# A change to a kernel

A Trainium2 kernel in raw Bass. Each change is traced through the code before it is run; then its result is given, and at the end why.

## The inputs

From the reference program:

~~~python
D_MODEL = 1024
BATCH = 1
SEQ = 128
DEPTH = 2
DEC_BATCH = 1
DEC_SEQ = 512
PAST_LEN = 128
GRID_W = 64
EPS = 1e-6
N_MOD = 6
SSD_HEADDIM = 64
SSD_HEADS = D_MODEL // SSD_HEADDIM
SSD_INNER = SSD_HEADS * SSD_HEADDIM
SSD_GROUPS = 2
SSD_STATE = 128
SSD_CONV_W = 3
SSD_CHUNK = 128
SSD_XBC = SSD_INNER + 2 * SSD_GROUPS * SSD_STATE
SC_WIDTH = D_MODEL
SC_CONV_W = 3
MIX0_IN = SSD_INNER + SSD_XBC + 2 * SSD_HEADS + 3 * SC_WIDTH
MIX0_OUT = SSD_INNER + SC_WIDTH
NA_HEAD_DIM = 64
NA_HEADS = D_MODEL // NA_HEAD_DIM
NA_INNER = NA_HEADS * NA_HEAD_DIM
NA_KH = 8
NA_KW = 16
Q_BLOCK = 128
D_FF = ((8 * D_MODEL // 3 + 255) // 256) * 256
FFN_CONV_W = 3
N_SSD_LAYERS = (DEPTH + 1) // 2
N_NA_LAYERS = DEPTH // 2
kernel_name = 'hybrid_ssd_conv_natten_prefix_dit_step'
~~~

The reference program's inputs, by name, type and shape:

~~~text
x_prompt: float32 [1, 128, 1024]
x_sample: float32 [1, 512, 1024]
state_ssd: float32 [1, 1, 2, 16, 64, 128]
cache_k: float32 [1, 1, 128, 16, 64]
cache_v: float32 [1, 1, 128, 16, 64]
c: float32 [1, 1024]
c_ctx: float32 [1024]
ada_w: float32 [2, 1024, 6144]
ada_b: float32 [2, 6144]
norm_mix_g: float32 [2, 1024]
norm_ffn_g: float32 [2, 1024]
ssd_w_in: float32 [1, 1024, 5664]
ssd_conv_w: float32 [1, 3, 1536]
ssd_conv_b: float32 [1, 1536]
ssd_dt_bias: float32 [1, 2, 16]
ssd_a_log: float32 [1, 2, 16]
ssd_d: float32 [1, 2, 16]
ssd_norm_g: float32 [1, 1024]
sc_conv_w: float32 [1, 3, 1024]
mix0_w_out: float32 [1, 2048, 1024]
na_w_qkv: float32 [1, 1024, 3072]
na_rpb: float32 [1, 16, 15, 31]
na_w_out: float32 [1, 1024, 1024]
ffn_w_gate: float32 [2, 1024, 2816]
ffn_w_up: float32 [2, 1024, 2816]
ffn_conv_w: float32 [2, 3, 2816]
ffn_w_down: float32 [2, 2816, 1024]
final_norm_g: float32 [1024]
~~~

## The kernel

This version passes the check below. Parts that the changes do not touch are left out, as marked.

~~~python
from contextlib import ExitStack, contextmanager
import concourse.bass as bass
from concourse import mybir
F32 = mybir.dt.float32
F32R = mybir.dt.float32r
I32 = mybir.dt.int32
ALU = mybir.AluOpType
ACT = mybir.ActivationFunctionType
P = 128
D = 1024
C = D // P
NCTX, NLAT = 128, 512
PAD = 4
LAT0 = NCTX + PAD
T = LAT0 + NLAT
HALF = T // 2
NB0 = HALF - LAT0
HEADS, HD, NS = 16, 64, 128
GROUPS = 2
LC = NLAT // P
# ... lines 21 to 23 left out
ROWS = NLAT // GRID_W
# ... lines 25 to 34 left out
KINDS = 5
K_DA, K_SUM, K_DT, K_END, K_DEC = range(KINDS)
# ... lines 37 to 66 left out
U_BG = U_DT + 2 * HEADS
# ... lines 68 to 75 left out
class Steps:
    def __init__(self, eng, sem):
        self.eng, self.sem, self.base, self.n = eng, sem, 0, 0
    def did(self, ins):
        ins.then_inc(self.sem, 1)
        self.n += 1
    def wait(self):
        self.eng.wait_ge(self.sem, self.base + self.n)
    def then_wait(self, ins):
        self.did(ins)
        self.wait()
# ... lines 87 to 92 left out
            assert self.n == per, f"steps per iteration: {self.n}"
        self.base, self.n = start + count * per, 0
def trunk(nc, x_prompt, x_sample, state_ssd, cache_k, cache_v, c, c_ctx, ada_w, ada_b, norm_mix_g, norm_ffn_g,
          ssd_w_in, ssd_conv_w, ssd_conv_b, ssd_dt_bias, ssd_a_log, ssd_d, ssd_norm_g, sc_conv_w, mix0_w_out,
          na_w_qkv, na_rpb, na_w_out, ffn_w_gate, ffn_w_up, ffn_conv_w, ffn_w_down, final_norm_g,
          y_prompt, y_sample, new_state, new_k, new_v):
    x_dram = nc.dram_tensor("x_spill", [P, C * T], F32, kind="Internal").ap()
    tab_dram = nc.dram_tensor("bias_table", [HEADS, DR * TABW], F32, kind="Internal").ap()
    with ExitStack() as ctx:
        def sb(name, shape, dt=F32):
            return ctx.enter_context(nc.sbuf_tensor(name, shape, dt))
        def sem(name):
            return ctx.enter_context(nc.semaphore(name))
        raw = sb("raw", [P, RAW, C * P])
        w_hi = sb("w_hi", [P, RING, C * P], F32R)
        first_lo_at = -(-nc.sbuf_base // 32) * 32
        w_lo = sb("w_lo", [P, RING, C * P], F32R)
        assert nc.sbuf_base == first_lo_at + RING * C * P * 4, (nc.sbuf_base, first_lo_at)
        act_hi = sb("act_hi", [P, C * T], F32R)
        outs_at = -(-nc.sbuf_base // 32) * 32
        act_lo = sb("act_lo", [P, C * T], F32R)
        assert nc.sbuf_base == outs_at + C * T * 4, (nc.sbuf_base, outs_at)
        ident = sb("ident", [P, P])
        ones = sb("ones", [P, P])
        eps = sb("eps", [P, 2])
        zeros = sb("zeros", [P, C * PAD])
        tri = sb("tri", [P, 4, P])
        par = sb("par", [P, 4 * P])
        halfw = sb("halfw", [P, 48])
# ... lines 122 to 127 stand in the diff
        dskip = sb("dskip", [P, C])
        dld = sb("dld", [P, 2, HEADS])
        qi = sb("qi", [P, 1 + SPAN], I32)
        qf = sb("qf", [P, 4 + 3 * SPAN])
        masks = sb("masks", [P, 3, SPAN])
        dtb = sb("dtb", [P, 2, 2 * HEADS])
        at_base = -(-nc.sbuf_base // 32) * 32
        arena_bytes = nc.sbuf_top - at_base
        def at(name, off, shape, dt=F32):
            n = 4
            for s in shape[1:]:
                n *= s
            assert off + n <= arena_bytes, (name, off + n, arena_bytes)
            return nc.alloc_sbuf_tensor_at(name, shape, dt, offset=at_base + off)
        CT = C * T * 4
        X0 = 2 * CT + 4 * T * 4
        x = at("x", X0, [P, C * T])
        AFTER = X0 + CT
        ROW = 2592
        tok = at("tok", 0, [P, NC, D])
        prow = at("prow", 5 * D * 4, [P, 4, P])
        tabr = at("tabr", 5 * D * 4 + 2048, [HEADS, DR, DC])
        tab = at("tab", 5 * D * 4 + 2048 + 1888, [HEADS, DR, TABW])
        rms = at("rms", AFTER, [P, T])
        rinv = at("rinv", AFTER + ROW, [P, T])
        nt = at("nt", AFTER + 2 * ROW, [P, 2, T])
        nx = at("nx", AFTER + 4 * ROW, [P, C - OWN, T])
        N0 = 108032
        acc = at("acc", N0, [P, T])
        sq = at("sq", N0 + ROW, [P, T])
        arow = at("arow", N0 + ROW, [4, ADA_N])
        frow = at("frow", 0, [2, 2 * D])
        first_at = [2 * CT, AFTER + 4 * ROW, AFTER + 4 * ROW + 8192, AFTER + 4 * ROW + 16384,
                    (arena_bytes - ADA * C * P * 4) // 32 * 32]
        first = [at(f"first{n}", o, [P, C, 2 * P]) for n, o in enumerate(first_at)]
        first += [nc.alloc_sbuf_tensor_at(f"first{5 + n}", [P, C, 2 * P], F32, offset=first_lo_at + n * 2 * C * P * 4) for n in range(2)]
# ... lines 164 to 166 left out
        yb_lo = at("yb_lo", CT, [P, C * T], F32R)
        bc = at("bc", 2 * CT, [P, 4, T])
        o = [X0]
        def mix(name, shape, dt=F32):
            n = 4
            for s in shape[1:]:
                n *= s
            t = at(name, o[0], shape, dt)
            o[0] += (n + 31) // 32 * 32
            return t
        ada = at("ada", (arena_bytes - ADA * C * P * 4) // 32 * 32, [P, ADA, C * P])
        mbuf = mix("mbuf", [P, 5, NLAT])
        cs = mix("cs", [P, 4, NLAT])
        xdw = mix("xdw", [P, 4, NC, P])
        hin = mix("hin", [P, 2, LC, P])
        gm = mix("gm", [P, 2, NC * P])
        btok = mix("btok", [P, NC, NS])
        h0 = mix("h0", [P, 2, NS])
        xsj = mix("xsj", [P, T])
        zs = mix("zs", [P, T])
        cgs = mix("cgs", [P, T])
        gpad = mix("gpad", [P, T + 2])
# ... lines 189 to 194 stand in the diff
        dtt = at("dtt", CT + 13312, [P, 6, NC * 32])
        dtrow = at("dtrow", CT + 17152, [2 * HEADS, T])
        f_hi = at("f_hi", 0, [P, FA * T], F32R)
        f_lo = at("f_lo", AFTER, [P, FA * T], F32R)
        fg = [at("fg0", FA * T * 4, [P, T + 2]), at("fg1", FA * T * 4 + ROW, [P, T + 2])]
        ft = [at("ft0", FA * T * 4 + 2 * ROW, [P, T]), at("ft1", FA * T * 4 + 3 * ROW, [P, T])]
        fe = [at("fe0", FA * T * 4 + 4 * ROW, [P, T]), at("fe1", FA * T * 4 + 5 * ROW, [P, T])]
        fa = [at("fa0", FA * T * 4 + 6 * ROW, [P, T]), at("fa1", AFTER + FA * T * 4, [P, T])]
        TQ = NLAT + NCTX
        kt = at("kt", 0, [P, C * TQ])
        qt = at("qt", C * TQ * 4, [P, C * TQ])
        vwin = at("vwin", 2 * C * TQ * 4, [P, 8 * P])
        sbf = at("sbf", 2 * C * TQ * 4, [P, 2, 384])
        kct = at("kct", 2 * C * TQ * 4 + 2 * TQ * 4, [P, C * P])
        ao = [X0]
        def na(name, shape, dt=F32):
            n = 4
            for s in shape[1:]:
                n *= s
            t = at(name, ao[0], shape, dt)
            ao[0] += (n + 31) // 32 * 32
            return t
# ... lines 217 to 230 left out
        outs = nc.alloc_sbuf_tensor_at("outs", [P, NC, D], F32, offset=outs_at)
        gx = at("gx", N0 + 2 * ROW, [P, 2, T])
        root_t = at("root_t", N0 + 4 * ROW, [P, NC, 2])
        rinv_t = at("rinv_t", N0 + 4 * ROW + 64, [P, NC, 2])
        ps = ctx.enter_context(nc.psum_tensor("ps", [P, 8, 512], F32))
        S = {n: sem(n) for n in (
# ... lines 237 to 243 left out
            "group_ready prep_ready xtok_ready xtok_taken ctok_ready ctok_taken rows_ready rows_exp seg_ready "
# ... lines 245 to 270 left out
        def rows(dram, k0, k1, col):
            return dram.rearrange("(k p) n -> p k n", p=P)[:, k0:k1, bass.ds(col, P)]
# ... lines 273 to 276 left out
        def _(sp):
# ... lines 278 to 308 left out
            sp.dma_start(wdt[:], w_in.rearrange("(k p) n -> p k n", p=P)[:, :, U_DT:U_DT + 2 * HEADS]
                         ).then_inc(S["wdt_loaded"], 16)
            all_partitions = [[0, P], [1, 2 * HEADS]]
            for n, v in enumerate((ssd_dt_bias, ssd_a_log)):
                sp.dma_start(dtb[:, n, :], bass.AP(tensor=v.tensor, offset=0, ap=all_partitions)
                             ).then_inc(S["dskip_loaded"], 16)
            sp.dma_start(dld[:].rearrange("p a h -> p (a h)"), bass.AP(tensor=ssd_d.tensor, offset=0, ap=all_partitions)
# ... lines 316 to 340 left out
            def ada_rows(lay, col, k):
                wide = MODS * D
                return bass.AP(tensor=ada_w.tensor, offset=col + (lay * D + 2 * k * P) * wide, ap=[[wide, P], [P * wide, 2], [1, ADA_N]])
# ... lines 344 to 348 left out
            def state_of(j):
                return bass.AP(tensor=state_ssd.tensor, offset=j * (P * NS), ap=[[NS, P], [HEADS * HD * NS, 2], [1, NS]])
# ... lines 351 to 358 left out
            for lay, j0, j1, sec0 in ((0, 1, MODS - 2, 2), (1, MODS - 2, C, 2 - MODS)):
                with sp.Fori(j0, j1) as j:
# ... lines 361 to 392 left out
            def windows_of(h):
                return [bass.AP(tensor=tab_dram.tensor, offset=h * (DR * TABW) + r * TABW, ap=[[1, QW], [TABW, ROWS], [1, 48]])
# ... lines 395 to 428 left out
        def _(pool):
            st = Steps(pool, S["pool"])
            g = nc.gpsimd
            st.did(g.memset(ident[:], 0.0))
            st.did(g.memset(ones[:], 1.0))
            st.did(g.memset(eps[:], EPS))
            st.did(g.memset(zeros[:], 0.0))
            st.did(g.memset(tri[:], 1.0))
            st.wait()
            g.affine_select(out=ident[:], in_=ident[:], compare_op=ALU.not_equal, fill=1.0, base=0, pattern=[[-1, P]], channel_multiplier=1)
            for n, (op, sign) in enumerate(((ALU.is_ge, 1), (ALU.is_ge, -1), (ALU.is_gt, 1), (ALU.is_gt, -1))):
                last = g.affine_select(out=tri[:, n, :], in_=tri[:, n, :], compare_op=op, fill=0.0, base=0,
# ... lines 441 to 444 left out
            def low(b, i, s):
                pool.wait_ge(S["high_split"], b + s + 1 + 4 * i)
                g.tensor_tensor(w_lo[:, s], raw[:, s % RAW], w_hi[:, s], ALU.subtract).then_inc(S["low_split"], 1)
            def ring_low(slot, base, ring, i, t):
                pool.wait_ge(S["high_split"], base + t + 1 + len(ring) * i)
                g.tensor_tensor(w_lo[:, t % RING], slot[0], w_hi[:, t % RING], ALU.subtract).then_inc(S["low_split"], 1)
# ... lines 451 to 483 left out
            with pool.Fori(0, C) as i:
                for hh in range(2):
                    pool.wait_ge(S[f"win_loaded{hh}"], 128 * i + 128)
                    pool.wait_ge(S["bias_used"], 2 * i + hh + 1)
                    for t in range(3):
                        dst = bias[:, hh, t, 0:256].rearrange("p (k r c) -> p k r c", k=2, r=ROWS)
                        w = win[:, hh, :, TSTART[t]:TSTART[t] + SPAN].rearrange("p r (k c) -> p k r c", k=2)
                        m = masks[:, t, :].rearrange("p (k c) -> p k c", k=2).unsqueeze(2).broadcast_to([P, 2, ROWS, QW])
                        last = g.tensor_tensor(dst, w, m, ALU.add)
# ... lines 493 to 500 left out
        def chunk_of(buf, k, cols=slice(0, T)):
            return buf[:, k * T + cols.start:k * T + cols.stop]
        @block.tensor
        def _(pe):
            t = nc.tensor
            def half_slot(tset, s, ks, src_hi, src_lo, first, last, k0=0, before=None):
                for k in ks:
# ... lines 508 to 511 left out
                    for h in range(2):
                        cols = slice(h * HALF, h * HALF + HALF)
# ... lines 514 to 516 left out
                    for h in range(2):
                        cols = slice(h * HALF, h * HALF + HALF)
# ... lines 519 to 531 left out
            def norm_stats(n):
                bank = 2 if n == 0 else 6
# ... lines 534 to 536 left out
                for b in range(2):
                    mm = t.matmul(ps[:, bank + b, 0:HALF], ones[:], acc[:, b * HALF:b * HALF + HALF], start=True, stop=True)
# ... lines 539 to 541 left out
            def ada_tile(bank, base, per, i, slot, n):
                pe.wait_ge(S["low_split"], base + slot + 1 + per * i)
                for k in range(2):
                    for w, last in ((w_hi, False), (w_lo, True)):
                        mm = t.matmul(ps[0:4, bank, :], csil_r[:, 2 * n + k, :], w[:, slot % RING, k * ADA_N:k * ADA_N + ADA_N],
                                       start=(n == 0 and k == 0 and not last), stop=(n == 3 and k == 1 and last))
                mm.then_inc(S["slot_used"], 1)
            def ada_columns(bank, col):
                for n in range(ADA_N // P):
                    mm = t.matmul(ps[:, bank, col + 2 * n:col + 2 * n + 2], arow[:, n * P:n * P + P], sel[:], start=True, stop=True)
# ... lines 552 to 554 left out
            for n, r in enumerate((112, 120, 3 * FC, 3 * FC)):
                mm = t.transpose(ps[:, 4, n * P:n * P + r], prow[0:r, n, :], ident[0:r, 0:r])
# ... lines 557 to 559 left out
            for s in range(C):
                if s >= 2:
                    pe.wait_ge(S["x_copied"], s - 1)
                for n in range(LC):
                    t.transpose(ps[:, 5 + s % 2, n * P:n * P + P], tok[:, n, s * P:s * P + P], ident[:])
                t.transpose(ps[:, s % 2, 0:P], tok[:, LC, s * P:s * P + P], ident[:]).then_inc(S["x_transposed"], 1)
            FIRST_BANKS = [7, 4, 0, 1]
            def first_columns(n):
                pe.wait_ge(S["first_copied"], n + 1)
                for q in range(4 * n, 4 * n + 4):
                    mm = t.matmul(ps[:, 5, 2 * q:2 * q + 2], frow[:, q * P:q * P + P], ident[0:2, 0:2], start=True, stop=True)
# ... lines 571 to 585 left out
            for k in range(C):
                pe.wait_ge(S["act_ready"], k + 1)
                for h in range(2):
                    out, cols = ps[0:2 * HEADS, 5 + h, 0:HALF], slice(h * HALF, h * HALF + HALF)
# ... lines 590 to 596 left out
            for n in range(NC):
                c0 = LAT0 + n * P if n < LC else 0
                mm = t.transpose(ps[:, 5, n * 32:n * 32 + 32], dtrow[:, c0:c0 + P], ident[0:2 * HEADS, 0:2 * HEADS])
            mm.then_inc(S["dt_summed"], 1)
            for s in range(1, 4):
                whole_tile(SLOT_IN, 0, s, 0, 4, s)
            pe.wait_ge(S["sc_ready"], 1)
            for n in range(NC):
                f, bwd = sc[:, n, K_DA, 0:HEADS], sc[:, n, K_DA, HEADS:2 * HEADS]
                for q, (lhs, rhs) in enumerate(((tri[:, 0, :], f), (tri[:, 1, :], bwd), (tri[:, 3, :], f), (tri[:, 2, :], bwd))):
                    t.matmul(ps[:, 6, n * 96 + q * HEADS:n * 96 + q * HEADS + HEADS], lhs, rhs, start=True, stop=True)
                mm = t.matmul(ps[:, 6, n * 96 + 64:n * 96 + 96], ones[:], sc[:, n, K_DA, :], start=True, stop=True)
            mm.then_inc(S["sums_ready"], 1)
            def group_scores(g):
                for n in range(NC):
                    c0 = LAT0 + n * P if n < LC else 0
                    bank, off = (5, n * P) if n < LC else (7, 0)
                    t.matmul(ps[:, bank, off:off + P], bc[:, g, c0:c0 + P], bc[:, 2 + g, c0:c0 + P], start=True, stop=True)
                    bank = 6 if n < LC else 4
                    mm = t.transpose(ps[:, bank, off:off + P], bc[:, g, c0:c0 + P], ident[:])
                mm.then_inc(S["group_summed"], 1)
            for s in range(4):
                whole_tile(SLOT_IN + 4, 0, s, 4, 4, s)
# ... lines 620 to 633 stand in the diff
                def gemm_half(s, h, i=i):
                    if h == 0:
                        pe.wait_ge(S["low_split"], base + MAIN[s] + 1 + len(MIX_RING) * i)
                        tile_free(TILE_MIX + 4 * j0, 4, i, s)
                    mm = half_slot(s % 2, MAIN[s] % RING, range(4 * h, 4 * h + 4), act_hi, act_lo, h == 0, h == 1)
                    if h == 1:
                        mm.then_inc(S["slot_used"], 1)
                def section(n):
                    if n == 4:
                        pe.wait_ge(S["row_copied"], 2 * (j0 + i) + 1)
                    t_slot = [t for t, kind in enumerate(MIX_RING) if kind == "a"][n]
                    ada_tile(7, base, len(MIX_RING), i, t_slot, n % 4)
                def bank5_free(n):
                    pe.wait_ge(S["seg_ready"], 5 * (j0 + i) + n)
                if i is None:
                    gemm_half(0, 0, 0)
                    return
                pe.wait_ge(S["prep_ready"], j0 + i + 1)
# ... lines 652 to 663 stand in the diff
                t.transpose(ps[:, 4, P:2 * P], h0[:, 0, :], ident[:])
# ... lines 665 to 671 stand in the diff
                mm.then_inc(S["hf_ready"], 1)
                gemm_half(1, 1)
# ... lines 674 to 680 stand in the diff
                mm.then_inc(S["hb_ready"], 1)
                gemm_half(2, 0)
                bank5_free(4)
                for h in range(2):
                    for r in range(2):
                        lhs = col[:, LC * KINDS + K_DA, r, h:h + 1].broadcast_to([P, P])
                        mm = t.matmul(ps[:, 5, (2 * h + r) * P:(2 * h + r + 1) * P], lhs, tri[:, r, :], start=True, stop=True)
                mm.then_inc(S["rows_ready"], 1)
                gemm_half(2, 1)
                def outputs(h):
                    pe.wait_ge(S["m_ready"], 3 * (j0 + i) + h + 1)
                    if h == 0:
                        pe.wait_ge(S["hb_taken"], j0 + i + 1)
                    hc = slice(64 * h, 64 * h + 64)
                    for n in range(LC):
                        out, cols = ps[64 * h:64 * h + 64, 6, n * P:n * P + P], slice(n * P, n * P + P)
                        for r in range(2):
                            t.matmul(out, xdw[:, r, n, hc], mbuf[:, 2 * h + r, cols], start=(r == 0), stop=False)
                        for r in range(2):
                            mm = t.matmul(out, hin[:, r, n, hc], cs[:, 2 * h + r, cols], start=False, stop=(r == 1))
                    return mm
                section(4)
# ... lines 703 to 709 left out
                pe.wait_ge(S["row_copied"], 2 * (j0 + i) + 2)
                ada_columns(4, 3 * P + 2 * ADA_N // P)
                pe.wait_ge(S["m_ready"], 3 * (j0 + i) + 3)
# ... lines 713 to 784 left out
            def turn_out(i, k):
# ... lines 786 to 788 left out
                for n in range(LC):
                    t.transpose(ps[:, 4 + k, n * P:n * P + P], gx[:, k, LAT0 + n * P:LAT0 + n * P + P], ident[:])
                t.transpose(ps[:, 6 + k, 0:P], gx[:, k, 0:NCTX], ident[:]).then_inc(S["gx_turned"], 1)
# ... lines 792 to 794 left out
            def v_windows(i, s):
                pe.wait_ge(S["v_windowed"], 4 * i + s + 1)
                pe.wait_ge(S["v_taken"], 4 * i + s + 1)
                bank = 4 + 2 * (s % 2)
                for w in range(8):
                    mm = t.transpose(ps[:, bank + w // 4, (w % 4) * P:(w % 4) * P + P], vwin[:, w * P:w * P + P], ident[:])
# ... lines 801 to 809 left out
            for n in range(C):
                mm = t.transpose(ps[:, 4 + n // 4, (n % 4) * P:(n % 4) * P + P], kc[:, n * P:n * P + P], ident[:])
# ... lines 812 to 819 left out
            def scores(i, u):
# ... lines 821 to 825 left out
                if b < LC:
                    src = kt[:, bass.ds(i * TQ + WIN[b], NLAT - GRID_W + SPAN)]
                    grid = bass.AP(tensor=src.tensor, offset=src.offset, ap=[src.ap[0], [QW, 2], [GRID_W, ROWS], [1, QW]])
                    t.matmul(ps[:, u % 2, 0:256], q, grid, start=True, stop=True)
                    mm = t.matmul(ps[:, u % 2, 256:384], q, kct[:, bass.ds(i * P, P)], start=True, stop=True)
                else:
                    mm = t.matmul(ps[:, u % 2, 256:384], q, kt[:, bass.ds(i * TQ + NLAT, NCTX)], start=True, stop=True)
                mm.then_inc(S["scores_ready"], 1)
            def turn(i, u):
                pe.wait_ge(S["probs_ready"], 10 * i + u + 3)
                pe.wait_ge(S["pt_copied"], 10 * i + u + 1)
                for k in range(3) if u % NC < LC else [2]:
                    mm = t.transpose(ps[:, 2 + u % 2, k * P:k * P + P], pbf[:, u % 2, k * P:k * P + P], ident[:])
# ... lines 839 to 852 left out
            def turn_outputs(i):
                pe.wait_ge(S["o_taken"], 2 * i + 4)
                pe.wait_ge(S["o_low"], i + 1)
                for n in range(LC):
                    t.transpose(ps[:, 6, n * P:n * P + P], ot[:, n, :], ident[:])
                t.transpose(ps[:, 7, P:2 * P], kx[:], ident[:])
                t.transpose(ps[:, 7, 0:P], ot[:, LC, :], ident[:]).then_inc(S["o_transposed"], 1)
# ... lines 860 to 895 left out
        def _(act):
# ... lines 897 to 909 left out
            def root(n):
                bank = 2 if n == 0 else 6
                a(eps[:, 1:2], eps[:, 0:1], ACT.Sqrt)
                act.wait_ge(S["squares_summed"], n + 1)
                a(F(rms[:]), ps[:, bank:bank + 2, 0:HALF], ACT.Sqrt, scale=1.0 / D, bias=eps[:, 0:1]).then_inc(S["rms_ready"], 1)
# ... lines 915 to 922 left out
            def normed_all(n, shift):
# ... lines 924 to 927 left out
                for q in range(C - OWN):
# ... lines 929 to 933 left out
                    st.then_wait(ins)
# ... lines 935 to 947 left out
            def copy_row(bank, used_at, squared):
                act.wait_ge(S["slot_used"], used_at)
                act.wait_ge(S["squares_used"], squared)
                a(arow[:], ps[0:4, bank, :], ACT.Copy).then_inc(S["row_copied"], 1)
# ... lines 952 to 957 left out
            for n, bank in enumerate((7, 4, 0, 1)):
# ... lines 959 to 961 left out
                a(frow[:, n * 4 * P:(n + 1) * 4 * P], ps[0:2, bank, :], ACT.Copy).then_inc(S["first_copied"], 1)
# ... lines 963 to 986 left out
            a(F(dtrow[:]), ps[0:2 * HEADS, 5:7, 0:HALF], ACT.Copy).then_inc(S["dtrow_ready"], 1)
# ... lines 988 to 994 left out
            a(sc[:, :, K_END, :], sums_ps[:, :, 32:64], ACT.Exp)
            a(sc[:, :, K_DEC, :], sums_ps[:, :, 64:96], ACT.Exp).then_inc(S["sums_exp"], 1)
# ... lines 997 to 999 left out
            for g in range(GROUPS):
                j0 = (C // GROUPS) * g
                with act.Fori(0, C // GROUPS) as i:
                    j = j0 + i
# ... lines 1004 to 1009 left out
                    def rows_exp(u):
                        act.wait_ge(S["rows_ready"], 5 * (j0 + i) + u + 1)
                        a(cs[:, u, :], ps[:, 5, :], ACT.Exp).then_inc(S["rows_exp"], 1)
                    def seg_exp(u):
                        act.wait_ge(S["seg_ready"], 5 * (j0 + i) + u + 1)
                        a(mbuf[:, u, :], mbuf[:, u, :], ACT.Exp).then_inc(S["seg_exp"], 1)
                    act.wait_ge(S["prep_ready"], j0 + i + 1)
# ... lines 1017 to 1034 left out
                    act.wait_ge(S["tile_free0"], (TILE_MIX + 4 * j0) // 2 + 2 + 2 * i)
                    splits(10)
                    a(cgs[:], gpad[:, 1:T + 1], ACT.Copy, scale=par[:, bass.ds(R_SCW + C + j0 + i, 1)]).then_inc(S["conv_scaled"], 1)
# ... lines 1038 to 1041 left out
                    act.wait_ge(S["cstate_taken"], j0 + i + 1)
                    for r in range(2):
                        act.dma_start(new_state[0, 0, r].rearrange("h p n -> (h p) n")[bass.ds((j0 + i) * P, P), :],
                                      sto[:, r, :]).then_inc(S["cstate_stored"], 16)
                    act.wait_ge(S["ya_ready"], j0 + i + 1)
                    square(1, xs, j0 + i)
                    splits(15)
                    act.wait_ge(S["cstate_stored"], 32 * (j0 + i) + 32)
# ... lines 1050 to 1144 left out
            with act.Fori(0, 2) as i:
                for s in range(4):
# ... lines 1147 to 1149 left out
                    a(qt[:, bass.ds(q0 + NLAT, NCTX)], ps[:, 2 * (s % 2), 0:NCTX], ACT.Copy, scale=scale)
# ... lines 1151 to 1167 left out
            def outputs_high(i):
                act.wait_ge(S["o_transposed"], i + 1)
                a(act_hi[:, bass.ds(i * T + LAT0, NLAT)].rearrange("p (r b c) -> p b r c", r=ROWS, b=QB),
# ... lines 1171 to 1207 left out
            for n in OUT_ACT:
                st.then_wait(a(outs[:, n, :], outs[:, n, :], ACT.Copy, scale=rinv_t[:, n, 0:1]))
                act.dma_start(y_sample[0, n * P:n * P + P, :], outs[:, n, :]).then_inc(S["stored"], 16)
            act.wait_ge(S["stored"], 16 * NC)
        @block.vector
        def _(dve):
            v = nc.vector
            st = Steps(dve, S["dve"])
            tt, ts, stt = v.tensor_tensor, v.tensor_scalar, v.scalar_tensor_tensor
            def used(b, i, s):
                dve.wait_ge(S["slot_used"], b + s + 1 + 4 * i)
            def bcast(ap, axis, shape):
                return ap.unsqueeze(axis).broadcast_to(shape)
            dve.wait_ge(S["par_transposed"], 1)
            for n, r in enumerate((112, 120, 3 * FC, 3 * FC)):
                ins = v.tensor_copy(par[:, n * P:n * P + r], ps[:, 4, n * P:n * P + r])
            ins.then_inc(S["par_ready"], 1)
            dve.wait_ge(S["par_ready"], 1)
            st.did(ts(halfw[:], par[:, R_CW:R_CW + 48], 0.5, None, ALU.mult))
            st.did(v.memset(x[:].rearrange("p (c t) -> p c t", c=C)[:, :, NCTX:LAT0], 0.0))
            st.did(v.memset(acc[:], 0.0))
            dve.wait_ge(S["csil_tanh"], 1)
            st.then_wait(stt(csil[:], csth[:].rearrange("p s k -> p k s"), 1.0,
# ... lines 1231 to 1236 stand in the diff
                if not (n == 0 and isinstance(c0, int) and c0 == 0):
                    dve.wait_ge(S["squares_used"], C * n + c0)
                tt(acc[:], acc[:], sq[:], ALU.add).then_inc(S["squares_used"], 1)
            for c0 in range(C):
                dve.wait_ge(S["x_transposed"], c0 + 1)
                v.tensor_copy(x[:, c0 * T + LAT0:c0 * T + T], ps[:, 5 + c0 % 2, :])
                v.tensor_copy(x[:, c0 * T:c0 * T + NCTX], ps[:, c0 % 2, 0:NCTX]).then_inc(S["x_copied"], 1)
                if c0 > 0:
                    add_squares(0, c0 - 1)
            add_squares(0, C - 1)
            dve.wait_ge(S["consts_ready"], 2)
            st.then_wait(v.tensor_single_scalar(qi[:, 0:1], qi[:, 0:1], QW - 1, ALU.bitwise_and))
            st.did(v.tensor_copy(qf[:, 0:1], qi[:, 0:1]))
            st.then_wait(v.tensor_copy(qf[:, 4:4 + SPAN], qi[:, 1:1 + SPAN]))
            st.did(ts(qf[:, 1:2], qf[:, 0:1], float(QW // 2), 0.0, ALU.subtract, ALU.max))
            st.did(v.tensor_copy(qf[:, 2:3], qf[:, 0:1]))
            st.then_wait(ts(qf[:, 3:4], qf[:, 0:1], float(QW // 2), None, ALU.min))
            kcf, dist, ok = (qf[:, 4 + n * SPAN:4 + (n + 1) * SPAN] for n in range(3))
            for n, last_col in enumerate((31.0, 31.0, 23.0)):
                st.then_wait(ts(dist, kcf, qf[:, 1 + n:2 + n], -1.0, ALU.add, ALU.mult))
                st.then_wait(ts(dist, dist, last_col, None, ALU.add))
                st.then_wait(ts(ok, dist, 0.0, None, ALU.is_ge))
                st.then_wait(stt(masks[:, n, :], dist, float(QW - 1), ok, ALU.is_le, ALU.mult))
                ins = ts(masks[:, n, :], masks[:, n, :], 1.0, BIG, ALU.subtract, ALU.mult)
                st.did(ins)
            dve.wait_ge(S["first_turned"], C // 2)
            st.then_wait(tt(mod[:, 0:2].rearrange("p m c s -> p (m c) s"), ps[:, 5, 0:4 * C].rearrange("p (m s) -> p m s", s=2),
                            bcast(par[:, R_ADAB:R_ADAB + 2 * C], 2, [P, 2 * C, 2]), ALU.add))
            dve.wait_ge(S["dskip_loaded"], 48)
            for h in range(2):
                hp = slice(64 * h, 64 * h + 64)
                ins = tt(dskip[hp, :], dld[hp, 0, h::2], dld[hp, 1, h::2], ALU.add)
# ... lines 1269 to 1277 left out
            def norm_start(n, sec=None, gain=None):
                if sec is not None:
                    st.did(stt(scale_a[:], mod[:, sec], 1.0, bcast(par[:, gain:gain + C], 2, [P, C, 2]), ALU.add, ALU.mult))
                    for dst in (act_hi, act_lo):
                        st.did(v.tensor_copy(dst[:].rearrange("p (c t) -> p c t", c=C)[:, :, NCTX:LAT0],
                                             zeros[:].rearrange("p (c t) -> p c t", c=C)))
                dve.wait_ge(S["rms_ready"], n + 1)
                if sec is None:
                    st.then_wait(v.reciprocal(rinv[:], rms[:]))
# ... lines 1287 to 1289 left out
            def new_sum():
                st.then_wait(v.memset(acc[:], 0.0))
            def norm(n, src, dst_hi, dst_lo, shift=None, gain=None):
                def low(c0, s):
                    dve.wait_ge(S["act_high"], C * n + 1 + c0)
                    if shift is None:
                        cols = bass.ds(c0 * T, T)
                        ins = tt(dst_lo[:, cols], nt[:, s], dst_hi[:, cols], ALU.subtract)
                    else:
                        for lo, hi, stream in STREAMS:
                            cols = bass.ds(c0 * T + lo, hi - lo)
                            bias = mod[:].rearrange("p m c s -> p (m c s)")[:, bass.ds((shift * C + c0) * 2 + stream, 1)]
                            ins = stt(dst_lo[:, cols], nt[:, s, lo:hi], bias, dst_hi[:, cols], ALU.add, ALU.subtract)
# ... lines 1303 to 1318 left out
                for q in range(C - OWN):
                    dve.wait_ge(S["act_high"], C * n + OWN + q + 1)
                    cols = slice((OWN + q) * T, (OWN + q + 1) * T)
                    tt(dst_lo[:, cols], nx[:, q], dst_hi[:, cols], ALU.subtract).then_inc(S["act_ready"], 1)
            dve.wait_ge(S["wdt_high"], 1)
            tt(wdt_lo[:], wdt[:], wdt_hi[:], ALU.subtract).then_inc(S["wdt_ready"], 1)
# ... lines 1325 to 1328 left out
            tt(csil_r[:, :, 2:4], csil[:], csil_r[:, :, 0:2], ALU.subtract)
            st.then_wait(v.memset(tab[:], 0.0))
            dve.wait_ge(S["table_loaded"], 16)
            for r in range(DR):
                st.did(v.tensor_copy(tab[:, DR - 1 - r, QW:QW + DC], tabr[:, r, DC - 1::-1]))
# ... lines 1334 to 1338 left out
            st.then_wait(tt(grid(xx), ps[:, 5, 0:NC * 32].rearrange("p (c n) -> p c n", c=NC), bcast(dtb[:, 0, :], 1, [P, NC, 32]), ALU.add))
            st.did(ts(mm_, xx, 0.0, None, ALU.max))
            st.then_wait(ts(ee, xx, -1.0, None, ALU.mult))
            tt(ee, ee, xx, ALU.min).then_inc(S["dt_exp"], 1)
            dve.wait_ge(S["dt_exp"], 2)
            st.then_wait(ts(zz, ee, 2.0, None, ALU.add))
            st.then_wait(v.reciprocal(zz, zz))
            st.then_wait(tt(zz, zz, ee, ALU.mult))
            st.then_wait(tt(qq, zz, zz, ALU.mult))
            st.then_wait(ts(pp, qq, 1.0 / 17.0, None, ALU.mult))
            for n in (15, 13, 11, 9, 7, 5, 3):
                st.then_wait(stt(pp, pp, 1.0 / n, qq, ALU.add, ALU.mult))
            st.then_wait(stt(pp, pp, 1.0, zz, ALU.add, ALU.mult))
            st.then_wait(stt(sc[:, :, K_DT, :], grid(pp), 2.0, grid(mm_), ALU.mult, ALU.add))
            dve.wait_ge(S["a_exp"], 1)
            stt(sc[:, :, K_DA, :], sc[:, :, K_DT, :], -1.0, bcast(dtb[:, 1, :], 1, [P, NC, 32]), ALU.mult, ALU.mult
                ).then_inc(S["sc_ready"], 1)
            st.did(v.memset(gpad[:, 0:1], 0.0))
            st.then_wait(v.memset(gpad[:, T + 1:T + 2], 0.0))
            def conv(w, w0, w2, n_cols, buf, dst):
                st.then_wait(stt(dst[:], buf[:, 0:T], w[:, bass.ds(w0, 1)], dst[:], ALU.mult, ALU.add))
                return stt(dst[:], buf[:, 2:T + 2], w[:, bass.ds(w2, 1)], dst[:], ALU.mult, ALU.add)
            def conv_in(tile, i, s, ci, n, dst):
                dve.wait_ge(S[f"tile_free{s % 2}"], tile // 2 + 1 + 2 * i)
                conv(halfw, ci, 2 * XBC + ci, T, gpad, cgs).then_inc(S["conv_ready"], 1)
                dve.wait_ge(S["conv_tanh"], n + 1)
                stt(dst, zs[:], 1.0, cgs[:], ALU.add, ALU.mult).then_inc(S["xin_ready"], 1)
            for s in range(4):
                conv_in(s, 0, s, C + s, s, bc[:, s, :])
            dve.wait_ge(S["sums_ready"], 1)
            sums_ps = ps[:, 6, 0:NC * 96].rearrange("p (n q) -> p n q", n=NC)
            v.tensor_copy(sc[:, :, K_SUM, :], sums_ps[:, :, 0:32]).then_inc(S["sc_ready"], 1)
            dve.wait_ge(S["sums_exp"], 1)
            st.did(tt(sc[:, :, K_END, :], sc[:, :, K_END, :], sc[:, :, K_DT, :], ALU.mult))
            lat_cols, ctx_cols = slice(0, NLAT), slice(NLAT, NC * P)
            def group_taken(g):
                dve.wait_ge(S["group_summed"], g + 1)
                for r in range(2):
                    tt(gm[:, r, lat_cols].rearrange("p (n l) -> p n l", n=LC), ps[:, 5, :].rearrange("p (n l) -> p n l", n=LC),
                       bcast(tri[:, r, :], 1, [P, LC, P]), ALU.mult)
                    tt(gm[:, r, ctx_cols], ps[:, 7, 0:P], tri[:, r, :], ALU.mult)
                v.tensor_copy(btok[:, 0:LC, :], ps[:, 6, :].rearrange("p (n l) -> p n l", n=LC))
                v.tensor_copy(btok[:, LC, :], ps[:, 4, 0:P]).then_inc(S["group_ready"], 1)
                dve.wait_ge(S["group_ready"], g + 1)
# ... lines 1383 to 1389 stand in the diff
            dve.wait_ge(S["xin_ready"], IN_SLOTS)
            def modulation(m0, n, cols):
                adab = bcast(par[:, bass.ds(R_ADAB + m0, n)], 2, [P, n, 2])
                tt(mod[:].rearrange("p m c s -> p (m c) s")[:, bass.ds(m0, n), :], cols.rearrange("p (m s) -> p m s", s=2), adab, ALU.add
                   ).then_inc(S["mod_ready"], 1)
            for g in range(GROUPS):
                if g > 0:
                    group_taken(g)
                j0 = (C // GROUPS) * g
                tb = TILE_MIX + 4 * j0
                MAIN = [t for t, kind in enumerate(MIX_RING) if kind == "m"]
                with st.loop(C // GROUPS, MIX_STEPS) as i:
                    j = j0 + i
                    st.wait()
                    st.did(v.tensor_copy(xsj[:], xs[:, bass.ds(j * T, T)]))
                    scv = sc[:].rearrange("p n k u -> p (n k u)")[:, bass.ds(2 * j, NC * KINDS * 32 - 14)]
                    pair = bass.AP(tensor=scv.tensor, offset=scv.offset, ap=[scv.ap[0], [32, NC * KINDS], [HEADS, 2], [1, 2]])
                    v.tensor_copy(col[:], pair).then_inc(S["prep_ready"], 1)
                    dve.wait_ge(S["prep_ready"], j + 1)
                    colv = col[:].rearrange("p (n k) r h -> p n k r h", k=KINDS)
                    def weighted(kind, r, q, lo, hi, src):
                        n = hi - lo
                        for h in range(2):
                            hc = slice(64 * h, 64 * h + 64)
                            wt = colv[:, lo:hi, kind, r, h:h + 1].broadcast_to([P, n, 64])
                            ins = tt(xdw[:, q, lo:hi, hc], src[:, :, hc], wt, ALU.mult)
                        return ins
                    def weighted_all(lo, hi, src):
                        for r in range(2):
                            weighted(K_DT, r, r, lo, hi, src)
                            ins = weighted(K_END, r, 2 + r, lo, hi, src)
                        return ins
                    def seg(u):
                        if u < 4:
                            dve.wait_ge(S["rows_exp"], 4 * j + u + 1)
                        else:
                            dve.wait_ge(S["rows_ready"], 5 * j + 5)
                        for n in range(4):
                            total = colv[:, n, K_SUM, u % 2, u // 2:u // 2 + 1] if u < 4 else colv[:, LC, K_SUM, n % 2, n // 2:n // 2 + 1]
                            ins = ts(mbuf[:, u, n * P:n * P + P], ps[:, 5, n * P:n * P + P], total, 0.0, ALU.subtract, ALU.min)
                        ins.then_inc(S["seg_ready"], 1)
                    def decayed(u):
                        dve.wait_ge(S["seg_exp"], 5 * j + u + 1)
                        ins = tt(mbuf[:, u, :], mbuf[:, u, :], gm[:, u % 2, lat_cols], ALU.mult)
                        ins = tt(cs[:, u, :], cs[:, u, :], bc[:, 2 + g, LAT0:T], ALU.mult)
                        return ins
                    def states(r):
                        dve.wait_ge(S["hb_ready" if r else "hf_ready"], j + 1)
                        for q in range(LC - 1):
                            src, dst = (q, q + 1) if r == 0 else (LC - 1 - q, LC - 2 - q)
                            from_ps = q if r == 0 else LC - 2 - q
                            for h in range(2):
                                hc = slice(64 * h, 64 * h + 64)
                                ins = stt(hin[:, r, dst, hc], hin[:, r, src, hc], colv[:, src, K_DEC, r, h:h + 1],
                                          ps[:, 4, from_ps * P + 64 * h:from_ps * P + 64 * h + 64], ALU.mult, ALU.add)
                            if q < LC - 2:
                                st.then_wait(ins)
# ... lines 1447 to 1458 left out
                    stt(F(zs[:]), F(zs[:]), 1.0, V(0), ALU.add, ALU.mult).then_inc(S["tile_free0"], 1)
# ... lines 1460 to 1469 left out
                    for r in range(2):
                        rl = slice(r * P, r * P + P)
                        ins = tt(m4[:, :, rl], m4[:, :, rl], bcast(gm[:, r, ctx_cols], 1, [P, 2, P]), ALU.mult)
# ... lines 1473 to 1475 left out
                    tt(F(gpad[:, 1:T + 1]), V(0), F(cgs[:]), ALU.mult).then_inc(S["tile_free0"], 1)
                    dve.wait_ge(S["conv_scaled"], j + 1)
                    st.then_wait(conv(par, R_SCW + j, R_SCW + 2 * C + j, T, gpad, cgs))
                    dve.wait_ge(S["y_ready"], j + 1)
                    skip = dskip[:, bass.ds(j, 1)]
                    st.then_wait(stt(xsj[:, LAT0:T], xsj[:, LAT0:T], skip, ps[:, 6, :], ALU.mult, ALU.add))
                    st.did(stt(xs[:, bass.ds(j * T + LAT0, NLAT)], xsj[:, LAT0:T], 0.5, zs[:, LAT0:T], ALU.mult, ALU.mult))
                    dve.wait_ge(S["cstate_ready"], j + 1)
                    v.tensor_copy(sto[:].rearrange("p r n -> p (r n)"), ps[:, 4, 0:2 * P]).then_inc(S["cstate_taken"], 1)
                    st.then_wait(stt(xsj[:, 0:NCTX], xsj[:, 0:NCTX], skip, ps[:, 4, 2 * P:3 * P], ALU.mult, ALU.add))
                    st.did(stt(xs[:, bass.ds(j * T, NCTX)], xsj[:, 0:NCTX], 0.5, zs[:, 0:NCTX], ALU.mult, ALU.mult))
# ... lines 1487 to 1489 left out
                    tt(F(yb[:, bass.ds(j * T, T)]), V(1), F(cgs[:]), ALU.mult).then_inc(S["tile_free1"], 1)
# ... lines 1491 to 1493 left out
            with dve.Fori(0, C) as i:
                dve.wait_ge(S["yb_high"], i + 1)
                cols = bass.ds(i * T, T)
                tt(yb_lo[:, cols], yb[:, cols], act_hi[:, cols], ALU.subtract).then_inc(S["yb_ready"], 1)
# ... lines 1498 to 1500 left out
            def residual(slots, k, m, sec, n=None):
                dve.wait_ge(S["slot_used"], slots)
                for bank, lo, hi, col0, stream in PIECES:
                    dst = x[:, bass.ds(m * T + col0, hi - lo)]
                    gate = mod[:].rearrange("p m c s -> p (m c s)")[:, bass.ds(2 * (sec * C + m) + stream, 1)]
                    ins = stt(dst, ps[:, 2 * k + bank, lo:hi], gate, dst, ALU.mult, ALU.add)
# ... lines 1507 to 1515 left out
            def ffn(lay):
                b, tb, f = SLOT_FFN[lay], TILE_FFN[lay], lay * FC
                for k in range(2):
                    st.did(v.memset(fg[k][:, 0:1], 0.0))
                    st.did(v.memset(fg[k][:, T + 1:T + 2], 0.0))
                new_sum()
                for f0, nf in FPARTS:
                    with st.loop(nf // 2, 2) as i:
                        for k in range(2):
# ... lines 1525 to 1530 left out
                            tt(F(fa[k][:]), V(1), F(fe[k][:]), ALU.mult).then_inc(S["tile_free1"], 1)
                            dve.wait_ge(S["ffn_high"], n)
                            cols = bass.ds((2 * i + k) * T, T)
                            tt(f_lo[:, cols], fa[k][:], f_hi[:, cols], ALU.subtract).then_inc(S["ffn_ready"], 1)
# ... lines 1535 to 1561 left out
            def reversed_tokens(dst, off, k):
                v.tensor_copy(dst[:, bass.ds(off, HALF)], ps[:, 2 * k + 1, HALF - 1::-1][:, 0:HALF])
                v.tensor_copy(dst[:, bass.ds(off + HALF, NB0)], ps[:, 2 * k, HALF - 1:LAT0 - 1:-1])
                return v.tensor_copy(dst[:, bass.ds(off + NLAT, NCTX)], ps[:, 2 * k, 0:NCTX])
            dve.wait_ge(S["x_spilled"], 32)
            with dve.Fori(0, 2) as i:
                for s in range(4):
# ... lines 1569 to 1572 left out
                    flat = vs[:, 0:NLAT]
                    windows = bass.AP(tensor=flat.tensor, offset=flat.offset, ap=[flat.ap[0], [8, 7], [GRID_W, ROWS], [1, QW]])
                    v.tensor_copy(vwin[:, 0:7 * P].rearrange("p (w r c) -> p w r c", w=7, r=ROWS), windows)
                    v.tensor_copy(vwin[:, 7 * P:8 * P], vs[:, NLAT:TQ]).then_inc(S["v_windowed"], 1)
# ... lines 1577 to 1589 left out
            st.then_wait(v.memset(qz[:], 0.0))
# ... lines 1591 to 1593 left out
            def queries(i, h):
                hp = slice(64 * h, 64 * h + 64)
                v.tensor_copy(qz[hp, h, 0:NLAT].rearrange("p (b r c) -> p b r c", b=QB, r=ROWS),
                              qt[hp, bass.ds(i * TQ, NLAT)].rearrange("p (r b c) -> p b r c", r=ROWS, b=QB))
                v.tensor_copy(qz[hp, h, NLAT:TQ], qt[hp, bass.ds(i * TQ + NLAT, NCTX)]).then_inc(S["q_taken"], 1)
            def scored(i, u):
# ... lines 1600 to 1607 left out
                v.tensor_tensor_reduce(sbf[:, u % 2, c0:384], ps[:, u % 2, c0:384], bias[:, h, bt, c0:384], -1.0, BIG,
                                       ALU.add, ALU.min, nmax[:, u % 2:u % 2 + 1]).then_inc(S["scores_taken"], 1)
# ... lines 1610 to 1612 left out
            def normalized(i, h):
                dve.wait_ge(S["probs_ready"], 10 * i + NC * (h + 1) + 2)
                st.then_wait(v.reciprocal(rsum[:, h, :], sums[:, h, :]))
                dve.wait_ge(S["o_ready"], 10 * i + NC * (h + 1) + 2)
                tt(ot[:, :, 64 * h:64 * h + 64], ps[:, 4 + h, 0:NC * 64].rearrange("p (n d) -> p n d", n=NC),
                   rsum[:, h, :].unsqueeze(2).broadcast_to([P, NC, 64]), ALU.mult).then_inc(S["o_taken"], 1)
            def keys_out(i):
                v.tensor_copy(kx[:], kt[:, bass.ds(i * TQ + NLAT, NCTX)])
            def outputs_low(i):
                dve.wait_ge(S["o_high"], i + 1)
                v.tensor_copy(kc[:, bass.ds(i * P, P)], ps[:, 7, P:2 * P])
                lat = bass.ds(i * T + LAT0, NLAT)
                tt(act_lo[:, lat].rearrange("p (r b c) -> p b r c", r=ROWS, b=QB), ps[:, 6, :].rearrange("p (b r c) -> p b r c", b=QB, r=ROWS),
                   act_hi[:, lat].rearrange("p (r b c) -> p b r c", r=ROWS, b=QB), ALU.subtract)
                cx = bass.ds(i * T, NCTX)
                tt(act_lo[:, cx], ps[:, 7, 0:NCTX], act_hi[:, cx], ALU.subtract).then_inc(S["o_low"], 1)
# ... lines 1629 to 1669 left out
_OUTS = [(1, NCTX, D), (1, NLAT, D), (1, 1, 2, HEADS, HD, NS), (1, 1, NCTX, HEADS, HD), (1, 1, NCTX, HEADS, HD)]
# ... lines 1671 to 1685 left out
~~~

## The check

Each version is built for the chip and then run in the instruction-level simulator with its race detector on. The run must end, and the outputs must be finite and agree with the reference within bounds. A version can fail by a data race, a semaphore race, a deadlock, NaN or inf, wrong values, a read of memory that it has not written, or a refusal by the build. The simulator fills memory that was never written with NaN and refuses most reads of bytes that still belong to an earlier tile. The race detector takes semaphore waits and drains, with what follows from them, as order. Queue order serves between TensorE's matmuls and transposes, except in the row-tile case below; on another engine it does not order a compute instruction's write after an earlier compute instruction's read, whatever the distance. It also counts as data races, when nothing orders them, two engines on one PSUM bank and 32-partition quadrant, reads included; two matmuls from different row tiles of one tiling mode into one bank and quadrant; and two Pool instructions in which different Q7 cores both read or both write the same 16 partitions, the cores being counted from each operand's start partition. A wait on an engine's compute instruction covers its earlier compute instructions. Most reads of SBUF or PSUM bytes last written under another tensor's name are refused, padding included.

## Change 1, to the kernel above

~~~diff
--- before.py
+++ after.py
@@ -122,6 +122,7 @@
         csil = sb("csil", [P, C, 2])
         csil_r = sb("csil_r", [P, C, 4], F32R)
         sel = sb("sel", [4, 2])
+        unit = sb("unit", [P, 2 * HEADS], F32R)
         csth = sb("csth", [P, 2, C])
         mod = sb("mod", [P, DEPTH * MODS, C, 2])
         scale_a = sb("scale_a", [P, C, 2])
@@ -189,6 +190,7 @@
         sc = mix("sc", [P, NC, KINDS, 2 * HEADS])
         col = mix("col", [P, NC * KINDS, 2, 2])
         sto = mix("sto", [P, 2, NS])
+        sum_rows = mix("sum_rows", [P, NLAT], F32R)
         wdt = at("wdt", CT + 10240, [P, C, 32])
         wdt_hi = at("wdt_hi", CT + 11264, [P, C, 32], F32R)
         wdt_lo = at("wdt_lo", CT + 12288, [P, C, 32], F32R)
@@ -620,14 +622,15 @@
             pe.wait_ge(S["sc_ready"], 2)
             pe.wait_ge(S["sums_exp"], 1)
             pe.wait_ge(S["xin_ready"], 4)
+            for n in range(LC):
+                bank, off = 4 + 3 * (n // 2), P + n % 2 * P
+                t.transpose(ps[0:2 * HEADS, bank, off:off + P], sc[:, n, K_SUM, :], ident[:])
             group_scores(0)
             for s in range(4):
                 whole_tile(SLOT_IN + 8, 0, s, 8, 4, s)
-            def rows_of(u):
-                for n in range(LC):
-                    lhs = col[:, n * KINDS + K_DA, u % 2, u // 2:u // 2 + 1].broadcast_to([P, P])
-                    mm = t.matmul(ps[:, 5, n * P:n * P + P], lhs, tri[:, u % 2, :], start=True, stop=True)
-                mm.then_inc(S["rows_ready"], 1)
+            def rows_of(j, u):
+                lhs = unit[:, bass.ds(2 * j + u % 2 * HEADS + u // 2, 1)].broadcast_to([P, P])
+                t.matmul(ps[:, 5, :], lhs, sum_rows[:], start=True, stop=True).then_inc(S["rows_ready"], 1)
             def mixer_pair(j0, i, more=True):
                 MAIN = [t for t, kind in enumerate(MIX_RING) if kind == "m"]
                 base = SLOT_MIX + len(MIX_RING) * j0
@@ -652,12 +655,12 @@
                 for n in range(LC):
                     mm = t.transpose(ps[:, 4, n * P:n * P + P], xsj[:, LAT0 + n * P:LAT0 + n * P + P], ident[:])
                 mm.then_inc(S["xtok_ready"], 1)
-                rows_of(0)
+                rows_of(j0 + i, 0)
                 gemm_half(0, 1)
                 section(0)
                 section(1)
                 bank5_free(1)
-                rows_of(1)
+                rows_of(j0 + i, 1)
                 pe.wait_ge(S["xtok_taken"], j0 + i + 1)
                 t.transpose(ps[:, 4, 0:P], xsj[:, 0:NCTX], ident[:])
                 pe.wait_ge(S["h0_loaded"], 16 * (j0 + i) + 16)
@@ -665,7 +668,7 @@
                 t.transpose(ps[:, 4, 2 * P:3 * P], h0[:, 1, :], ident[:]).then_inc(S["ctok_ready"], 1)
                 gemm_half(1, 0)
                 bank5_free(2)
-                rows_of(2)
+                rows_of(j0 + i, 2)
                 pe.wait_ge(S["ctok_taken"], j0 + i + 1)
                 for n in range(LC - 1):
                     mm = t.matmul(ps[:, 4, n * P:n * P + P], btok[:, n, :], xdw[:, 2, n, :], start=True, stop=True)
@@ -674,7 +677,7 @@
                 section(2)
                 section(3)
                 bank5_free(3)
-                rows_of(3)
+                rows_of(j0 + i, 3)
                 pe.wait_ge(S["hf_taken"], j0 + i + 1)
                 for n in range(LC - 1):
                     mm = t.matmul(ps[:, 4, n * P:n * P + P], btok[:, n + 1, :], xdw[:, 3, n + 1, :], start=True, stop=True)
@@ -1231,6 +1234,7 @@
                              par[:, R_C:R_C + 2 * C].rearrange("p (s k) -> p k s", s=2), ALU.add, ALU.mult))
             ts(csil[:], csil[:], 0.5, None, ALU.mult).then_inc(S["csil_ready"], 1)
             tt(sel[:], ident[0:4, 0:2], ident[0:4, 2:4], ALU.add)
+            tt(unit[:], ident[:, 0:2 * HEADS], ident[:, 2 * HEADS:4 * HEADS], ALU.add)
             st.wait()
             def add_squares(n, c0):
                 dve.wait_ge(S["squares_ready"], C * n + c0 + 1)
@@ -1383,7 +1387,12 @@
             for i in range(2):
                 if i == 1:
                     dve.wait_ge(S["x_spilled"], 16)
+                    st.then_wait(v.memset(sum_rows[:].bitcast(F32)[64:P, :], 0.0))
                     group_taken(0)
+                    for b in range(2):
+                        row, c2 = ps[0:2 * HEADS, 4 + 3 * b, P:3 * P], slice(2 * b * P, 2 * b * P + 2 * P)
+                        st.then_wait(v.tensor_copy(sum_rows[0:2 * HEADS, c2], row))
+                        st.did(tt(sum_rows[2 * HEADS:4 * HEADS, c2], row, sum_rows[0:2 * HEADS, c2], ALU.subtract))
                 for s in range(4):
                     conv_in(4 + s, i, s, 4 * i + s, 4 * i + 4 + s, xs[:, bass.ds((4 * i + s) * T, T)])
             dve.wait_ge(S["table_stored"], 16)
~~~

### Trace

1. Hunks in order.
- `unit`, [P, 32] F32R, is a new static tensor between `sel` and `csth`.
- `sum_rows`, [P, 512] F32R, is a new last `mix` tensor, after `sto`.
- PE: four transposes of `sc[:, n, K_SUM, :]` into banks 4 and 7, partitions 0 to 31, columns 128 to 383, ahead of `group_scores(0)`.
- PE: `rows_of(j, u)` is now one matmul of a broadcast `unit` column against `sum_rows` into bank 5. The four calls pass `j0 + i`.
- DVE: `unit` is written after `sel`.
- DVE, at `i == 1`: memset of `sum_rows` partitions 64 to 127, then after `group_taken(0)` two copies and two subtracts from banks 4 and 7.

2. `unit`: `tt(unit[:], ident[:, 0:2 * HEADS], ident[:, 2 * HEADS:4 * HEADS], ALU.add)`. Row p of column q is 1 for p = q and p = q + 32. Is `ident` complete? The DVE stream has waited on `par_transposed`, whose PE transposes read `ident`, and `sel` reads the same tensor one line above. Both inputs start at partition 0. The static growth is 128 bytes per partition. The later `st.wait()` counts only counted steps, but PE reads `unit` after `prep_ready`, an increment on a much later DVE compute instruction, and a wait on an engine's compute instruction covers its earlier compute instructions.

3. The PE transposes. Does a bank clash arise? n = 0, 1 go to bank 4 at offsets 128 and 256; n = 2, 3 go to bank 7 at 128 and 256. `group_scores` writes columns 0 to 127 of banks 4 and 7, so the columns are disjoint. Every one of these is a complete single write, so cleared written-bits harm no accumulation. `K_SUM` is copied by the DVE line that raises `sc_ready` to 2, and PE waits for 2 first.

4. The DVE reads: `group_taken(0)` begins with `group_summed >= 1`, which comes from a PE instruction after the four transposes. Row slices are columns 128 to 383 of banks 4 and 7, matching b = 0, 1 and destination columns 0:256 and 256:512. The copy takes one PSUM input; the subtract takes one PSUM and one SBUF input, output at partition 32. Partitions 0:32, 32:64 and 64:128 of `sum_rows` are then all written.

5. Is the new product equal to the old? The old row was the sum of `K_DA` against `tri[:, u % 2]`; `K_SUM` holds exactly `tri[:, 0]` against the forward half and `tri[:, 1]` against the backward half. The column index `2 * j + u % 2 * HEADS + u // 2` gives r = u % 2, h = u // 2, head 2j + h. For j = 0, u = 3 it is 17; for j = 7, u = 3 it is 31, in bounds. The high part and remainder are both summed by the two ones in a column. N = 512 fills one bank exactly.

6. Placement of `sum_rows`. C = 8, T = 132 + 512 = 644, CT = 20608. X0 = 2·20608 + 4·2576 = 51520. NC is 5, since `prow` starts at `5 * D * 4` after `tok`. Bytes in `mix` order:
- `mbuf` 10240, `cs` 8192, `xdw` 10240: 28672.
- `hin` 4096, `gm` 5120, `btok` 2560, `h0` 1024: 41472.
- `xsj`, `zs`, `cgs`, each 2576 rounded to 2592, and `gpad` 2584 rounded to 2592: 51840.
- `sc` 3200, `col` 400 rounded to 416, `sto` 1024: 56480.

The old end is 51520 + 56480 = 108000, just under `N0 = 108032`. `sum_rows` occupies 108000 to 110048. `acc = at("acc", N0, [P, T])` occupies 108032 to 110608. They share 2016 bytes per partition: columns 8 to 511 of `sum_rows` and 0 to 503 of `acc`. The assert in `at` tests only `off + n <= arena_bytes`, so nothing printed refuses the overlap.

7. Is `acc` dead while `sum_rows` lives? `sum_rows` is written at `i == 1` of the input loop and read by `rows_of` in every mixer iteration up to j = 7. In the mixer ACT issues `square(1, xs, j0 + i)` per iteration, the squares for norm 1. The consumer is `add_squares(n, c0)`: `tt(acc[:], acc[:], sq[:], ALU.add)`, reading and writing all of `acc`. The call for n = 1 and its `new_sum()` are on lines left out. The waits tie it to the mixer, though: `copy_row` waits on `squares_used` in the same loop, and one `sq` buffer holds one tile, so the eight squares cannot pile up until the loop's end.

8. Three places for zeroing `acc` are followed.
- Zeroed before the `sum_rows` writes: the first `add_squares(1, 0)` reads columns 0 to 503 of `acc`, last written under the name `sum_rows`. That read is refused.
- Zeroed after them and before the mixer: `rows_of(0, 0)` reads `sum_rows` columns 8 to 511, last written as `acc`. That read is refused.
- Zeroed inside the first iteration after its rows: the next `rows_of(1, 0)` meets bytes of `acc`.

No order of the two buffers avoids a foreign read.

9. Could a data race be met earlier? For j = 0 the four row matmuls are followed by `rows_ready`, ACT's `rows_exp` and DVE's `seg_ready`, so DVE has seen them finish before the squares that follow `ya_ready`. In the next iteration, an `acc` update against PE's `rows_of(1, ·)` might lack order, depending on the unseen position, but with zeroing before the loop the foreign read comes first. The earlier reader of `acc`, `norm_stats(0)`, is long complete: the normalised activations behind `group_summed` depend on it.

10. The memset at `i == 1` waits on `x_spilled`; `x` ends at 72128, so that wait is not needed for these bytes. `first3` ends at 98880 + 8192 = 107072, below `sum_rows`. No further clash shows there.

11. Weighing: the arithmetic, indices, PSUM columns and waits of the change hold. The certain fault is the 2016-byte overlap of `sum_rows` with the live sum `acc`, on every schedule. The forecast is a refused read of bytes that belong to another tensor; without that rule the values would be wrong. A race on the same bytes is the second possibility.

Verdict before the run: it reads memory that it has not written, or goes out of bounds (chance of passing: 4 in 100).

### Result

The version was refused by the build.

~~~text
AssertionError: a register-held lhsT / LDWEIGHTS address is not supported with float32r operands
  line 505, in trunk: @block.tensor
  line 729, in _: mixer_pair(0, i)
  line 658, in mixer_pair: rows_of(j0 + i, 0)
  line 633, in rows_of: t.matmul(ps[:, 5, :], lhs, sum_rows[:], start=True, stop=True).then_inc(S["rows_ready"], 1)
~~~

## Trying a fix

The build refuses the matmul of `rows_of`, called from `mixer_pair(0, i)`. Its `lhs` is `unit[:, bass.ds(2 * j + u % 2 * HEADS + u // 2, 1)]` with `j = j0 + i`; `i` is a loop register and both operands are F32R. The old `lhs` sliced `col` at fixed places, so the new column index set it off. A repair needs fixed-address F32R columns: DVE can copy four per iteration ahead of `prep_ready`, as for `col`. Step 6's hidden overlap also needs mending: `sum_rows` ends at 110048, past 108032. `bc[:, 0]` has 2576 bytes and its last printed readers are in `group_scores(0)`, so 2048 bytes fit there once `group_taken(0)` has waited; zeroing must follow that wait. A 32-byte `pick` slot then ends exactly at `N0`.

~~~diff
--- before.py
+++ after.py
@@ -191,5 +191,6 @@
         col = mix("col", [P, NC * KINDS, 2, 2])
         sto = mix("sto", [P, 2, NS])
-        sum_rows = mix("sum_rows", [P, NLAT], F32R)
+        pick = mix("pick", [P, 2, 2], F32R)
+        sum_rows = at("sum_rows", 2 * CT, [P, NLAT], F32R)
         wdt = at("wdt", CT + 10240, [P, C, 32])
         wdt_hi = at("wdt_hi", CT + 11264, [P, C, 32], F32R)
@@ -629,6 +630,6 @@
             for s in range(4):
                 whole_tile(SLOT_IN + 8, 0, s, 8, 4, s)
-            def rows_of(j, u):
-                lhs = unit[:, bass.ds(2 * j + u % 2 * HEADS + u // 2, 1)].broadcast_to([P, P])
+            def rows_of(u):
+                lhs = pick[:, u % 2, u // 2:u // 2 + 1].broadcast_to([P, P])
                 t.matmul(ps[:, 5, :], lhs, sum_rows[:], start=True, stop=True).then_inc(S["rows_ready"], 1)
             def mixer_pair(j0, i, more=True):
@@ -656,10 +657,10 @@
                     mm = t.transpose(ps[:, 4, n * P:n * P + P], xsj[:, LAT0 + n * P:LAT0 + n * P + P], ident[:])
                 mm.then_inc(S["xtok_ready"], 1)
-                rows_of(j0 + i, 0)
+                rows_of(0)
                 gemm_half(0, 1)
                 section(0)
                 section(1)
                 bank5_free(1)
-                rows_of(j0 + i, 1)
+                rows_of(1)
                 pe.wait_ge(S["xtok_taken"], j0 + i + 1)
                 t.transpose(ps[:, 4, 0:P], xsj[:, 0:NCTX], ident[:])
@@ -669,5 +670,5 @@
                 gemm_half(1, 0)
                 bank5_free(2)
-                rows_of(j0 + i, 2)
+                rows_of(2)
                 pe.wait_ge(S["ctok_taken"], j0 + i + 1)
                 for n in range(LC - 1):
@@ -678,5 +679,5 @@
                 section(3)
                 bank5_free(3)
-                rows_of(j0 + i, 3)
+                rows_of(3)
                 pe.wait_ge(S["hf_taken"], j0 + i + 1)
                 for n in range(LC - 1):
@@ -1388,6 +1389,7 @@
                 if i == 1:
                     dve.wait_ge(S["x_spilled"], 16)
-                    st.then_wait(v.memset(sum_rows[:].bitcast(F32)[64:P, :], 0.0))
                     group_taken(0)
+                    st.then_wait(v.tensor_copy(sum_rows[64:P, :].rearrange("p (a b) -> p a b", b=C * PAD),
+                                               bcast(zeros[64:P, :], 1, [64, NLAT // (C * PAD), C * PAD])))
                     for b in range(2):
                         row, c2 = ps[0:2 * HEADS, 4 + 3 * b, P:3 * P], slice(2 * b * P, 2 * b * P + 2 * P)
@@ -1414,4 +1416,6 @@
                     scv = sc[:].rearrange("p n k u -> p (n k u)")[:, bass.ds(2 * j, NC * KINDS * 32 - 14)]
                     pair = bass.AP(tensor=scv.tensor, offset=scv.offset, ap=[scv.ap[0], [32, NC * KINDS], [HEADS, 2], [1, 2]])
+                    for r in range(2):
+                        v.tensor_copy(pick[:, r, :], unit[:, bass.ds(2 * j + r * HEADS, 2)])
                     v.tensor_copy(col[:], pair).then_inc(S["prep_ready"], 1)
                     dve.wait_ge(S["prep_ready"], j + 1)
~~~

PE now reads `pick` at fixed addresses. `prep_ready` orders its filling before the rows, and the fifth `rows_ready` orders the next filling after them. `sum_rows` leaves `acc` alone; its zeroes now come from `zeros`, written as F32R. The chief risks are a left-out reader of `bc[:, 0]`, a refusal of the zero-step F32R column, and the subtract's output at partition 32, since the build stopped before the vector block. A pass is more likely than not. Chance of passing: 68 in 100.

The patched version passed the check.

The run confirms the cause: with `pick` at fixed addresses the build goes through and the check passes, though the patched version was not run on a chip. The patch cures the fault for the check. It gives up zeroing ahead of `group_taken(0)` and adds two copies per iteration. Moving `sum_rows` and zeroing from `zeros` were not tested alone. That no left-out line reads `bc[:, 0]` later was a guess, which the pass supports. Fixed-address F32R columns may not be the only repair: before the change the columns for `rows_of` were F32 at fixed places in `col`, and F32 columns at a fixed address were not tried in the patch.

## Why change 1 failed

The deciding rule comes from the build's message: a float32r stationary operand needs an address that is fixed when the kernel is built. Before the change, the columns for `rows_of` were selected by `j` on VectorE alone, in `v.tensor_copy(col[:], pair)`, and `col` was F32 besides.

The second fault, the overlap of `sum_rows` with `acc`, never ran, because the build stopped first. It stays an inference, since the calls that zero and add to `acc` for norm 1 are left out. Its rule is the check's: most reads of bytes last written under another tensor's name are refused, and `at` tests only the end of the arena, not overlap with its neighbours.

On a chip. The build refuses this version, so no program exists and nothing reaches a chip.

The trace in hindsight. Step 5 missed the fault, though what it states holds. It ran `2 * j + u % 2 * HEADS + u // 2` for j = 0 and j = 7 and found it "in bounds"; step 2 checked how `unit` is written, its size and its order before PE's reads. Neither asked whether a matmul may take a float32r stationary operand at an address that depends on the loop register. The printed code held a hint: the other selections by `j` for `rows_of` were staged through `col`, and the printed float32r stationary `csil_r[:, 2 * n + k, :]` has a Python index. The rule itself had to be known.

Step 11 said that the indices of the change hold, which is false for the register-held index of `unit`. It ranked the overlap first, but a build refusal comes before any run. The arithmetic of step 6 recounts correctly, yet that fault was not run. The patched version does not have it: `sum_rows` lies in the bytes of `bc[:, 0]`, and of the new tensors only `pick` follows `sto`, ending exactly at `N0`.

To carry over. When a change makes a matmul's stationary operand float32r, or gives a float32r one a new index, check that its address is not held in a register, such as a loop's. If it is, one repair is to copy the chosen columns to a fixed address first, as the patch does with `pick`.
